# A change to a kernel

A Trainium2 kernel in Tile. Each change is traced through the code before it is run; then its result is given, and at the end why.

## The inputs

From the reference program:

~~~python
D_MODEL = 2048
BATCH = 1
SEQ = 256
DEPTH = 2
N_A_LAYERS = DEPTH // 2
N_B_LAYERS = DEPTH - N_A_LAYERS
CONV_WIDTH = 31
N_HEADS = 16
HEAD_DIM = D_MODEL // N_HEADS
D_FF = -(-(8 * D_MODEL) // (3 * 256)) * 256
BRANCHES = ((128, 1), (512, 4), (2048, 16))
BLOCK = 128
RMS_EPS = 1e-6
LN_EPS = 1e-5
kernel_name = "yoco_conformer_dilated_alibi"
_drawn_inputs = setup_inputs
def setup_inputs(seed: int = 0) -> dict:
    key = jax.random.key(seed)
    ks = jax.random.split(key, 24)
    D, F, W = D_MODEL, D_FF, CONV_WIDTH
    def dense(k, shape, fan_in):
        return jax.random.normal(k, shape, jnp.float32) * (fan_in ** -0.5)
    def gain(k, shape):
        return 1.0 + 0.02 * jax.random.normal(k, shape, jnp.float32)
    def bias(k, shape):
        return 0.02 * jax.random.normal(k, shape, jnp.float32)
    return {
        "x": jax.random.normal(ks[0], (BATCH, SEQ, D), jnp.float32),
        "a_norm_g": gain(ks[1], (N_A_LAYERS, D)),
        "conv_w1": dense(ks[2], (N_A_LAYERS, D, 2 * D), D),
        "conv_b1": bias(ks[3], (N_A_LAYERS, 2 * D)),
        "conv_dw": dense(ks[4], (N_A_LAYERS, W, D), W),
        "conv_dw_b": bias(ks[5], (N_A_LAYERS, D)),
        "conv_ln_g": gain(ks[6], (N_A_LAYERS, D)),
        "conv_ln_b": bias(ks[7], (N_A_LAYERS, D)),
        "conv_w2": dense(ks[8], (N_A_LAYERS, D, D), D),
        "conv_b2": bias(ks[9], (N_A_LAYERS, D)),
        "kv_norm_g": gain(ks[10], (D,)),
        "w_k": dense(ks[11], (D, D), D),
        "w_v": dense(ks[12], (D, D), D),
        "b_norm_g": gain(ks[13], (N_B_LAYERS, D)),
        "w_q": dense(ks[14], (N_B_LAYERS, D, D), D),
        "w_o": dense(ks[15], (N_B_LAYERS, D, D), D),
        "ffn_norm_g": gain(ks[16], (DEPTH, D)),
        "ffn_w_gate": dense(ks[17], (DEPTH, D, F), D),
        "ffn_w_up": dense(ks[18], (DEPTH, D, F), D),
        "ffn_w_down": dense(ks[19], (DEPTH, F, D), F),
        "final_norm_g": gain(ks[20], (D,)),
    }
def setup_inputs(seed=0):
    import zlib
    import numpy as np
    out = dict(_drawn_inputs(seed))
    spreads = {}
    factors = {'a_norm_g': 3.868,
     'conv_b1': 3.753,
     'conv_ln_g': 3.528,
     'conv_ln_b': 4.124,
     'kv_norm_g': 7.289,
     'b_norm_g': 8.0,
     'ffn_norm_g': 3.105,
     'final_norm_g': 2.864}
    for name, (base, spread) in spreads.items():
        noise = np.random.default_rng([zlib.crc32(name.encode()), seed]).standard_normal(out[name].shape)
        drawn = base * np.exp(spread * noise) if base else spread * noise
        out[name] = __import__('jax').numpy.asarray(drawn.astype(out[name].dtype))
    for name, factor in factors.items():
        out[name] = (out[name] * factor).astype(out[name].dtype)
    return out
~~~

## The kernel

This version passes the check below.

~~~python
from contextlib import ExitStack, nullcontext
import numpy as np
import concourse.bass as bass
import concourse.tile as tile
from concourse import mybir
from concourse._compat import with_exitstack
F32 = mybir.dt.float32
F32R = mybir.dt.float32r
AF = mybir.ActivationFunctionType
ALU = mybir.AluOpType
AX = mybir.AxisListType
PSUM = bass.MemoryType.PSUM
P = 128
D = 2048
S = 256
DT = D // P
F = 5632
FT = F // P
NH = 16
TAPS = 31
PAD = TAPS - 1
RMS_EPS = 1e-6
LN_EPS = 1e-5
SCALE = P ** -0.5
SLOPES = [2.0 ** (-8.0 * (h + 1) / NH) for h in range(NH)]
BRANCHES = ((128, 1), (512, 4), (2048, 16))
GK, NB = 4, 256
GKV, NBV = 2, 512
RAW, AHEAD = 4, 2
NATIVE = 4
TAPS_OF = [(6, 0)] * 13 + [(6, 6), (6, 10), (3, 16)]
_VEC = {}
_NV = 0
for _n, _w in (("a_g", DT), ("b1", 2 * DT), ("dw", DT * TAPS), ("dw_b", DT), ("ln_g", DT), ("ln_b", DT),
               ("b2", DT), ("kv_g", DT), ("b_g", DT), ("f0_g", DT), ("f1_g", DT), ("eps", 2)):
    _VEC[_n] = _NV
    _NV += _w
C_ONES, C_ID, C_DIST, C_CNT = 0, P, 2 * P, 5 * P
_NC = 8 * P
def _constants():
    c = np.zeros((P, _NC), np.float32)
    c[:, C_ONES:C_ONES + P] = 1.0 / D
    c[:, C_ID:C_ID + P] = np.eye(P, dtype=np.float32)
    p = np.arange(P)[:, None]
    k = np.arange(P)[None, :]
    for i, (qo, ko) in enumerate(((0, 0), (P, 0), (P, P))):
        dist = (p + qo) - (k + ko)
        cnt = np.zeros((P, P), np.float32)
        for window, dil in BRANCHES:
            cnt += (dist >= 0) & (dist % dil == 0) & (dist <= window)
        c[:, C_DIST + i * P:C_DIST + (i + 1) * P] = np.where(cnt > 0, dist, 1e30)
        c[:, C_CNT + i * P:C_CNT + (i + 1) * P] = cnt
    return c
FIRST, LINE = 16512, 512
def _up(n, k):
    return -(-n // k) * k
def _bc(ap, n):
    return ap.unsqueeze(1).broadcast_to([ap.shape[0], n, ap.shape[1]])
@with_exitstack
def trunk(ctx: ExitStack, tc: tile.TileContext, xT, vec, const, w1, w2, wk, wv, wq, wo, wg0, wu0, wd0, wg1, wu1, wd1, fing, out):
    nc = tc.nc
    fp = ctx.enter_context(tc.tile_pool(name="fp", bufs=1))
    vecs = fp.tile([P, _NV], F32, name="vecs")
    small = {n: [fp.tile([P, 8], F32, name=f"{n}{i}") for i in range(k)] for n, k in (("table", 2), ("rstdn", 1), ("den", 3), ("m", 2), ("ss", 2))}
    turn = dict.fromkeys(small, 0)
    used_b = _up(4 * _NV, 32) + 32 * sum(map(len, small.values()))
    fp.tile([P, (_up(FIRST + used_b, LINE) - FIRST - used_b) // 4], F32, name="fill")
    def little(name, n):
        i = turn[name]
        turn[name] = (i + 1) % len(small[name])
        return small[name][i][:, 0:n]
    cp = ctx.enter_context(tc.tile_pool(name="cp", bufs=1))
    rp = ctx.enter_context(tc.tile_pool(name="rp", bufs=1))
    wp = ctx.enter_context(tc.tile_pool(name="wp", bufs=1))
    sp = ctx.enter_context(tc.tile_pool(name="sp", bufs=2))
    cst = cp.tile([P, _NC], F32, name="cst")
    nc.scalar.dma_start(vecs[:, 0:3 * DT], vec[:, 0:3 * DT])
    ones = cst[:, C_ONES:C_ONES + P]
    ident = cst[:, C_ID:C_ID + P]
    rms_eps, ln_eps = (vecs[:, _VEC["eps"] + i:_VEC["eps"] + i + 1] for i in range(2))
    distm = cst[:, C_DIST:C_DIST + 3 * P]
    cnt = cst[:, C_CNT:C_CNT + 3 * P]
    def v(name, i, n=1):
        o = _VEC[name] + i
        return vecs[:, o:o + n]
    hT = rp.tile([P, DT, S], F32, name="hT")
    def new_x(pool, name, n=DT):
        return pool.tile([P, n, 2, S], F32R, name=name)
    blocks = []
    def plan(w, u, kt_n, gk=GK):
        blocks.extend((w, u, g, gk) for g in range(kt_n // gk))
    TURNS = ((0, 0), (1, 0), (0, 1), (1, 1), (0, 2), (0, 3), (1, 2), (1, 3))
    blocks.extend((w1, u, g, GK) for u, g in TURNS)
    for u in range(2, DT):
        plan(w1, u, DT)
    for g in range(DT // GK):
        blocks.extend((w2, u, g, GK) for u in range(2))
    for u in range(2, DT // 2):
        plan(w2, u, DT)
    for wg, wu, wd in ((wg0, wu0, wd0), (wg1, wu1, wd1)):
        for u in range(FT // 2):
            plan(wg, u, DT)
            plan(wu, u, DT)
        if wd is wd1:
            for c in range(D // NBV):
                plan(wd, c, FT, GKV)
        else:
            for u in range(DT // 2):
                plan(wd, u, FT)
            for c in range(D // NBV):
                plan(wv, c, DT, GKV)
            for w in (wk, wq, wo):
                for u in range(DT // 2):
                    plan(w, u, DT)
    ready = []
    used = [0]
    conv_pool = []
    def emit_block():
        i = len(ready)
        w, u, g, gk = blocks[i]
        shape = [P, gk, GK * NB // gk]
        native = NATIVE if g == 0 and (w is w1 or w is w2 and u < 2) else 0
        if native:
            raw = conv_pool[0].tile(shape, F32, name="rawn", bufs=2)
        else:
            raw = wp.tile(shape, F32, name="raw", bufs=RAW)
        hi = lo = None
        if native < gk:
            hi = wp.tile(shape, F32R, name="whi", bufs=AHEAD + 1)
            lo = wp.tile(shape, F32R, name="wlo", bufs=AHEAD + 1)
        src = w[u, g].rearrange("p (k n) -> p k n", k=gk)
        with_x = w is w1 and u == 0
        step = gk if not with_x else 1 if g == 0 else 2
        for s in range(0, gk, step):
            if with_x:
                load_x(GK * g + s, step)
            part = slice(s, s + step)
            nc.sync.dma_start(raw[:, part, :], src[:, part, :])
            part = slice(max(s, native), s + step)
            if part.start < part.stop:
                nc.scalar.copy(hi[:, part, :], raw[:, part, :])
                eng = nc.gpsimd if (w is w1 and u > 1) or (w is w2 and u < 2 and (u, g) in ((0, 1), (1, 1), (0, 2))) else nc.vector
                eng.tensor_tensor(out=lo[:, part, :], in0=raw[:, part, :], in1=hi[:, part, :].bitcast(F32), op=ALU.subtract)
        ready.append((raw, hi, lo))
        if with_x and g == DT // GK - 1:
            x_loaded()
    def next_block(w, u, g, ahead=AHEAD):
        i = used[0]
        used[0] += 1
        assert blocks[i][:3] == (w, u, g)
        while len(ready) < min(len(blocks), i + 1 + ahead):
            emit_block()
        return ready[i]
    queue = []
    def later(n, fn):
        queue.append([n, fn])
    def tick():
        for e in queue:
            e[0] -= 1
        for e in [e for e in queue if e[0] < 0]:
            queue.remove(e)
            e[1]()
    def flush():
        while queue:
            tick()
    one = ctx.enter_context(tc.tile_pool(name="one", bufs=1, space=PSUM))
    psum = []
    narrow_first = [False]
    def block(bk, x, hi, lo, tiles, kt_n):
        def wide():
            for kt, j, m, ws in tiles:
                nc.tensor.matmul(bk[:, m, :, :], hi[:, j, ws], x[:, kt, :, :], start=kt == 0, stop=kt == kt_n - 1 and m_last,
                                 skip_group_check=True)
        def narrow():
            for kt, j, m, ws in tiles:
                nc.tensor.matmul(bk[:, m, 0, :], lo[:, j, ws], x[:, kt, 0, :], start=False, stop=kt == kt_n - 1 and not m_last,
                                 skip_group_check=True)
        m_last = narrow_first[0] and tiles[0][0] > 0
        for fn in (narrow, wide) if m_last else (wide, narrow):
            fn()
        narrow_first[0] = not m_last
    def bank2():
        return psum[-1].tile([P, 2, 2, S], F32, name="pp", bufs=2)
    def aux(shape):
        return psum[-1].tile(shape, F32, name="aux", bufs=3 if len(psum) > 1 else 5)
    def project(w, u, kt_n, x):
        bk = bank2()
        for g in range(kt_n // GK):
            hi, lo = next_block(w, u, g)[1:]
            block(bk, x, hi, lo, [(g * GK + j, j, m, slice(m * P, (m + 1) * P)) for j in range(GK) for m in range(2)], kt_n)
            tick()
        return bk
    def project_mixed(w, units, x, xf):
        bks = [aux([P, 2, S]) if i else psum[-1].tile([P, 2, S], F32, name="pp", bufs=2) for i in range(len(units))]
        for u, g in TURNS if len(units) > 1 else [(0, g) for g in range(DT // GK)]:
            raw, hi, lo = next_block(w, units[u], g)
            for j in range(GK):
                kt = g * GK + j
                for m in range(2):
                    if kt < NATIVE:
                        passes = ((raw, xf[:, j, :]),)
                    else:
                        passes = ((hi, x[:, kt, 0, :]), (hi, x[:, kt, 1, :]), (lo, x[:, kt, 0, :]))
                    for i, (a, b) in enumerate(passes):
                        nc.tensor.matmul(bks[u][:, m, :], a[:, j, m * P:(m + 1) * P], b, start=kt == 0 and m == 0 and i == 0,
                                         stop=kt == DT - 1 and i == len(passes) - 1, skip_group_check=True)
            tick()
        return bks
    def project_pair(w, xf, x, bks):
        parts = [next_block(w, u, 0, 0)[0] for u in range(2)]
        for s in range(0, GK, 2):
            for bk, raw in zip(bks, parts):
                for kt in (s, s + 1):
                    for m in range(2):
                        nc.tensor.matmul(bk[:, m, 0, :], raw[:, kt, m * P:(m + 1) * P], xf[:, kt, :], start=kt == 0, stop=False,
                                         skip_group_check=True)
            yield
        for g in range(1, DT // GK):
            for u, bk in enumerate(bks):
                hi, lo = next_block(w, u, g, 0)[1:]
                tiles = [(g * GK + j, j, m, slice(m * P, (m + 1) * P)) for j in range(GK) for m in range(2)]
                for wide in ((True, False), (False, True))[u]:
                    for kt, j, m, ws in tiles:
                        if not wide:
                            nc.tensor.matmul(bk[:, m, 0, :], lo[:, j, ws], x[:, kt, 0, :], start=False, stop=False, skip_group_check=True)
                        else:
                            nc.tensor.matmul(bk[:, m, :, :], hi[:, j, ws], x[:, kt, :, :], start=False, stop=kt == DT - 1,
                                             skip_group_check=True)
                yield
    def project_nat(w, c, x, kt_n=DT, done=None):
        n = kt_n // GKV
        held = AHEAD + 1 if done else 0
        if done:
            outs = [aux([P, NBV]) for _ in range(2)]
        else:
            bk = bank2()
            outs = [bk[:, t, :, :].rearrange("p a b -> p (a b)") for t in range(2)]
        def tiles(hi, lo, g, j, t):
            kt = g * GKV + j
            o = outs[t]
            ts = slice(t * P, (t + 1) * P)
            nc.tensor.matmul(o, x[:, kt, 0, ts], hi[:, j, :], start=kt == 0, stop=False)
            nc.tensor.matmul(o, x[:, kt, 0, ts], lo[:, j, :], start=False, stop=False)
            nc.tensor.matmul(o, x[:, kt, 1, ts], hi[:, j, :], start=False, stop=kt == kt_n - 1)
        for g in range(n - held):
            hi, lo = next_block(w, c, g)[1:]
            for j in range(GKV):
                for t in range(2):
                    tiles(hi, lo, g, j, t)
            tick()
        last = []
        for t in range(2) if done else ():
            for g in range(n - held, n):
                if t == 0:
                    last.append(next_block(w, c, g)[1:])
                for j in range(GKV):
                    tiles(*last[g - n + held], g, j, t)
            done(t, outs[t])
        return outs
    def collect(bk, pool, name, bufs):
        t = pool.tile([P, 2, S], F32, name=name, bufs=bufs)
        nc.scalar.copy(t, bk[:, :, 1, :])
        nc.vector.tensor_tensor(out=t, in0=bk[:, :, 0, :], in1=t, op=ALU.add)
        return t
    def split_scaled(x, i, g):
        nc.scalar.activation(x[:, i, 0, :], hT[:, i, :], AF.Identity, scale=g)
        nc.vector.scalar_tensor_tensor(out=x[:, i, 1, :], in0=hT[:, i, :], scalar=g, in1=x[:, i, 0, :].bitcast(F32),
                                       op0=ALU.mult, op1=ALU.subtract)
    def table(func, ins):
        with tc.issue_after(ins):
            nc.scalar.activation(little("table", 1), ones[:, 0:1], func)
    class Norm:
        def __init__(self):
            self.acc = sp.tile([P, 2, S], F32, name="sqacc", bufs=2)
            self.n = 0
        def add(self, pair, square=nc.scalar, add=nc.gpsimd):
            sq = sp.tile([P, 2, S], F32, name="sq") if self.n else self.acc
            if square is nc.scalar:
                nc.scalar.activation(sq, pair, AF.Square)
            else:
                square.tensor_tensor(out=sq, in0=pair, in1=pair, op=ALU.mult)
            if self.n:
                add.tensor_tensor(out=self.acc, in0=self.acc, in1=sq, op=ALU.add)
            self.n += 1
        def rstd(self):
            st = aux([P, S])
            for i in range(2):
                nc.tensor.matmul(st, ones, self.acc[:, i, :], start=i == 0, stop=i == 1)
            r = sp.tile([P, S], F32, name="rstd")
            nc.scalar.activation(r, st, AF.Sqrt, bias=rms_eps)
            nc.vector.reciprocal(r, r)
            self.r = r
        def rstd_nat(self):
            st = aux([P, 2])
            for t in range(2):
                for i in range(2):
                    nc.tensor.matmul(st[:, t:t + 1], self.acc[:, i, t * P:(t + 1) * P], ones[:, 0:1], start=i == 0, stop=i == 1)
            r = little("rstdn", 2)
            nc.scalar.activation(r, st, AF.Sqrt, bias=rms_eps)
            nc.vector.reciprocal(r, r)
            self.rn = r
    def residual(bk, u, bias, norm):
        h2 = hT[:, 2 * u:2 * u + 2, :]
        if bias is None:
            nc.vector.tensor_tensor(out=h2, in0=bk[:, :, 0, :], in1=h2, op=ALU.add)
        else:
            for i in range(2):
                nc.vector.scalar_tensor_tensor(out=h2[:, i, :], in0=bk[:, i, 0, :], scalar=v(bias, 2 * u + i), in1=h2[:, i, :],
                                               op0=ALU.add, op1=ALU.add)
        nc.vector.tensor_tensor(out=h2, in0=bk[:, :, 1, :], in1=h2, op=ALU.add)
        norm.add(h2)
    def out_proj(w, kt_n, x, bias, g, first=()):
        nx = new_x(rp, "x")
        norm = Norm()
        for u in range(DT // 2):
            residual(first[u] if u < len(first) else project(w, u, kt_n, x), u, bias, norm)
            for i in (2 * u, 2 * u + 1):
                split_scaled(nx, i, v(g, i))
        return nx, norm
    x = new_x(rp, "x")
    norm = Norm()
    with tc.tile_pool(name="cv", bufs=1) as cv, tc.tile_pool(name="cvu", bufs=1) as cvu:
        conv_psum = ExitStack()
        psum.append(conv_psum.enter_context(tc.tile_pool(name="psc", bufs=1, space=PSUM)))
        conv_pool.append(cv)
        cT = cv.tile([P, DT, S], F32, name="cT")
        xf = cv.tile([P, NATIVE, S], F32, name="xf")
        diag = cv.tile([P, sum(n for _, n in TAPS_OF), P], F32, name="diag", tag="z")
        up = cvu.tile([P, DT, PAD + S], F32, name="up")
        nc.gpsimd.memset(up[:, :, 0:PAD], 0.0)
        warm = little("table", 1)
        nc.scalar.activation(warm, up[:, 0, 0:1], AF.Identity)
        def load_x(kt, n):
            nc.sync.dma_start(hT[:, kt:kt + n, :], xT[:, kt:kt + n, :])
            for j in range(kt, kt + n):
                if j < NATIVE:
                    nc.vector.tensor_scalar(out=xf[:, j, :], in0=hT[:, j, :], scalar1=v("a_g", j), scalar2=None, op0=ALU.mult)
                else:
                    split_scaled(x, j, v("a_g", j))
        def x_loaded():
            nc.sync.dma_start(cst, const)
            nc.sync.dma_start(vecs[:, 3 * DT:], vec[:, 3 * DT:])
            for j in range(0, DT, 2):
                norm.add(hT[:, j:j + 2, :], *((nc.gpsimd, nc.gpsimd) if j < 4 else (nc.scalar, nc.vector)))
        shift = None
        def glu(bk, j):
            nc.vector.tensor_tensor(out=bk, in0=bk, in1=_bc(norm.r, 2), op=ALU.mult)
            gate = cv.tile([P, S], F32, name="gate", bufs=2)
            sigmoid = nc.scalar.activation(gate, bk[:, 0, :], AF.Sigmoid, bias=v("b1", DT + j))
            nc.vector.scalar_tensor_tensor(out=up[:, j, PAD:], in0=bk[:, 1, :], scalar=v("b1", j), in1=gate, op0=ALU.add, op1=ALU.mult)
            return sigmoid.ins
        on_diag = [(j, k) for j in range(DT) for k in range(TAPS_OF[j][1])]
        n_diag = len(on_diag)
        def set_diag(i):
            j, k = on_diag[i]
            nc.scalar.activation(diag[:, i, :], ident, AF.Copy, scale=v("dw", j * TAPS + k))
        def conv(j):
            n_pool, n_pe = TAPS_OF[j]
            n_vec = TAPS - n_pool - n_pe
            acc = [aux([P, S]) for _ in range(3 if j == DT - 1 else 2)]
            pe_acc = acc[-1]
            begun = n_pe > 0 and j < DT - 1
            parts = []
            leaves = 0
            def tap(k):
                return up[:, j, k:k + S], v("dw", j * TAPS + k)
            def on_pe():
                for k in range(n_pe):
                    nc.tensor.matmul(pe_acc, diag[:, on_diag.index((j, k)), :], tap(k)[0], start=k == 0, stop=k == n_pe - 1)
            def on_vector(k, i):
                win, w = tap(k)
                if i < 2 and not (i and begun):
                    nc.scalar.activation(acc[i], win, AF.Copy, scale=w)
                else:
                    nc.vector.scalar_tensor_tensor(out=acc[i % 2], in0=win, scalar=w, in1=acc[i % 2], op0=ALU.mult, op1=ALU.add)
            def products(lo, hi):
                for k in range(lo, hi):
                    if k % 4 == 0:
                        parts.append(cv.tile([P, 4, S], F32, name="prod", bufs=3))
                    dst = parts[-1][:, k % 4, :]
                    if k == n_pool:
                        nc.scalar.activation(dst, shift, AF.Copy, scale=-1.0)
                    else:
                        win, w = tap(TAPS - n_pool + k)
                        if k == 0:
                            i = nc.scalar.activation(dst, win, AF.Identity, scale=w, bias=v("dw_b", j))
                        else:
                            i = nc.scalar.activation(dst, win, AF.Copy, scale=w)
                        last_product[:] = [i.ins]
            def step(n):
                if n == 0:
                    nonlocal leaves
                    leaves = n_pool + (shift is not None)
                if n == 0 and n_pe:
                    on_pe()
                vector = [i for i in range(n_vec) if i * 4 // n_vec == n]
                if j == DT - 1:
                    for i in vector:
                        on_vector(n_pe + i, i)
                if n < 2:
                    products(*((0, 4) if n == 0 else (4, leaves)))
                if j < DT - 1:
                    for i in vector:
                        on_vector(n_pe + i, i)
                a = parts[0]
                if n == 2:
                    for q in range(4, leaves, 4):
                        m = min(4, leaves - q)
                        nc.gpsimd.tensor_tensor(out=a[:, 0:m, :], in0=a[:, 0:m, :], in1=parts[q // 4][:, 0:m, :], op=ALU.add)
                    for m in (2, 1):
                        nc.gpsimd.tensor_tensor(out=a[:, 0:m, :], in0=a[:, 0:m, :], in1=a[:, m:2 * m, :], op=ALU.add)
                if n == 3:
                    for i, b in enumerate(acc):
                        nc.vector.tensor_tensor(out=cT[:, j, :], in0=b, in1=cT[:, j, :] if i else a[:, 0, :], op=ALU.add)
            return step
        def set_shift():
            nonlocal shift
            st = aux([P, S])
            nc.tensor.matmul(st, ones, cT[:, 0, :], start=True, stop=True)
            shift = cv.tile([P, S], F32, name="shift")
            nc.scalar.activation(shift, st, AF.Copy, scale=float(DT))
        last_product = []
        st = one.tile([P, 2, S], F32, name="st", tag="one")
        left = []
        sqa = []
        def stats(j):
            if j in (0, DT - 3, DT - 2, DT - 1):
                sq = cv.tile([P, S], F32, name=f"sq{j}", bufs=1)
                nc.scalar.activation(sq, cT[:, j, :], AF.Square)
                if j == 0:
                    sqa.append(sq)
            else:
                sq = cv.tile([P, S], F32, name="sq", bufs=2)
                nc.scalar.activation(sq, cT[:, j, :], AF.Square)
                nc.gpsimd.tensor_tensor(out=sqa[0], in0=sqa[0], in1=sq, op=ALU.add)
            nc.tensor.matmul(st[:, 0, :], ones, cT[:, j, :], start=j == 0, stop=j == DT - 1, skip_group_check=True)
            if j == DT - 3:
                nc.tensor.matmul(st[:, 1, :], ones, sqa[0], start=False, stop=False, skip_group_check=True)
            if j >= DT - 3:
                nc.tensor.matmul(st[:, 1, :], ones, sq, start=False, stop=j == DT - 1, skip_group_check=True)
        for j in range(DT):
            if j == 0:
                first = project_mixed(w1, (0, 1), x, xf)
            bk = first[j] if j < 2 else project_mixed(w1, (j,), x, xf)[0]
            if j == 0:
                norm.rstd()
                later(6, set_shift)
                later(8, lambda: nc.gpsimd.tensor_tensor(out=cT[:, 0:3, :], in0=cT[:, 0:3, :], in1=_bc(shift, 3), op=ALU.subtract))
            with tc.high_priority():
                sigmoid = glu(bk, j)
            step = conv(j)
            for n in range(4):
                later(n, lambda step=step, n=n: step(n))
            if 4 <= j < 13:
                with tc.issue_after(sigmoid):
                    for k in range((j - 4) * n_diag // 9, (j - 3) * n_diag // 9):
                        set_diag(k)
            if j < DT - 3:
                later(12, lambda j=j: stats(j))
            else:
                left.append(j)
        flush()
        table(AF.Sqrt, last_product[-1])
        for _ in range(3):
            emit_block()
        for j in left:
            stats(j)
        conv_psum.close()
        psum.append(ctx.enter_context(tc.tile_pool(name="ps", bufs=1, space=PSUM)))
        z = cv.tile([P, DT, 2, S], F32R, name="z", tag="z")
        bks = [bank2(), bank2()]
        pair = project_pair(w2, cT, z, bks)
        with tc.manual_schedule(engines={mybir.EngineType.Activation, mybir.EngineType.DVE, mybir.EngineType.Pool}):
            mu = cv.tile([P, S], F32, name="mu")
            rl = sp.tile([P, S], F32, name="rstd")
            groups = [(0, 1), (1, 1)] + [(j, 2) for j in range(2, DT, 2)]
            def centred(j, n, eng, m):
                c2 = cT[:, j:j + n, :]
                eng.tensor_tensor(out=c2, in0=c2, in1=_bc(m, n), op=ALU.subtract)
            def scaled(j, n):
                c2 = cT[:, j:j + n, :]
                nc.vector.tensor_tensor(out=c2, in0=c2, in1=_bc(st[:, 1, :], n), op=ALU.mult)
                for q in range(j, j + n):
                    nc.scalar.activation(cT[:, q, :], cT[:, q, :], AF.Silu, bias=v("ln_b", q), scale=v("ln_g", q))
            def parted(j, n):
                nc.vector.tensor_copy(z[:, j:j + n, 0, :], cT[:, j:j + n, :])
                nc.vector.tensor_tensor(out=z[:, j:j + n, 1, :], in0=cT[:, j:j + n, :], in1=z[:, j:j + n, 0, :].bitcast(F32), op=ALU.subtract)
            nc.scalar.activation(rl, st[:, 0, :], AF.Square)
            nc.scalar.copy(mu, st[:, 0, :])
            centred(*groups[0], nc.vector, st[:, 0, :])
            nc.vector.tensor_tensor(out=rl, in0=st[:, 1, :], in1=rl, op=ALU.subtract)
            nc.scalar.activation(rl, rl, AF.Sqrt, bias=ln_eps)
            centred(*groups[1], nc.vector, st[:, 0, :])
            for j, n in groups[5:]:
                centred(j, n, nc.gpsimd, mu)
            nc.vector.reciprocal(st[:, 1, :], rl)
            for i, (j, n) in enumerate(groups):
                if 2 <= i < 5:
                    centred(j, n, nc.vector, st[:, 0, :])
                scaled(j, n)
                if j in (1, 2):
                    next(pair)
                if j >= 8:
                    parted(j - 4, 2)
                if j == 10:
                    next(pair)
                    next(pair)
            emit_block()
            parted(12, 2)
            next(pair)
            parted(14, 2)
            next(pair)
            emit_block()
            emit_block()
            next(pair)
            next(pair)
            parted(0, 2)
            parted(2, 2)
        x, norm = out_proj(w2, DT, z, "b2", "f0_g", bks)
    silu = []
    def ffn_hidden(ff, wg, wu, x, norm):
        hid = new_x(ff, "hid", FT)
        for u in range(FT // 2):
            if u == 0:
                later(1, norm.rstd)
            bg = project(wg, u, DT, x)
            t = collect(bg, ff, "t", 4)
            nc.gpsimd.tensor_tensor(out=t, in0=t, in1=_bc(norm.r, 2), op=ALU.mult)
            silu.append(nc.scalar.activation(t, t, AF.Silu).ins)
            nc.gpsimd.tensor_tensor(out=t, in0=t, in1=_bc(norm.r, 2), op=ALU.mult)
            o = collect(project(wu, u, DT, x), ff, "t", 4)
            nc.vector.tensor_tensor(out=o, in0=o, in1=t, op=ALU.mult)
            nc.scalar.copy(hid[:, 2 * u:2 * u + 2, 0, :], o)
            nc.gpsimd.tensor_tensor(out=hid[:, 2 * u:2 * u + 2, 1, :], in0=o, in1=hid[:, 2 * u:2 * u + 2, 0, :].bitcast(F32),
                                    op=ALU.subtract)
        return hid
    with tc.tile_pool(name="ff", bufs=1) as ff:
        x, norm = out_proj(wd0, FT, ffn_hidden(ff, wg0, wu0, x, norm), None, "kv_g")
    with tc.tile_pool(name="at", bufs=1) as ap:
        vn = ap.tile([P, 2, D], F32, name="vn")
        kT = ap.tile([P, DT, S], F32, name="kT")
        o = new_x(ap, "o")
        def head(h, q):
            e = ap.tile([P, 3 * P], F32, name="e", bufs=3)
            den = little("den", 2)
            pT = ap.tile([P, 3, P], F32, name="pT", bufs=2)
            halves = ((0, slice(0, P)), (1, slice(P, 3 * P)))
            def weights():
                sc = aux([P, 3 * P])
                nc.tensor.matmul(sc[:, 0:P], q[:, 0:P], kT[:, h, 0:P], start=True, stop=True)
                nc.tensor.matmul(sc[:, P:3 * P], q[:, P:S], kT[:, h, :], start=True, stop=True)
                nc.vector.scalar_tensor_tensor(out=e, in0=distm, scalar=-SLOPES[h] / SCALE, in1=sc, op0=ALU.mult, op1=ALU.add)
                m = little("m", 2)
                for t, sl in halves:
                    nc.vector.tensor_reduce(out=m[:, t:t + 1], in_=e[:, sl], axis=AX.X, op=ALU.max)
                nc.vector.tensor_scalar(out=m, in0=m, scalar1=-SCALE, scalar2=None, op0=ALU.mult)
                for t, sl in halves:
                    nc.scalar.activation(e[:, sl], e[:, sl], AF.Exp, bias=m[:, t:t + 1], scale=SCALE)
                for t, sl in halves:
                    nc.vector.scalar_tensor_tensor(out=e[:, sl], in0=e[:, sl], scalar=1.0, in1=cnt[:, sl], op0=ALU.mult,
                                                   op1=ALU.mult, accum_out=den[:, t:t + 1])
                nc.vector.reciprocal(den, den)
                for t, sl in halves:
                    nc.scalar.activation(e[:, sl], e[:, sl], AF.Identity, scale=den[:, t:t + 1])
            def transpose():
                pt = one.tile([P, 3, P], F32, name="pt", tag="one")
                for a in range(3):
                    nc.tensor.transpose(pt[:, a, :], e[:, a * P:(a + 1) * P], ident)
                nc.scalar.copy(pT, pt)
            def values():
                po = aux([P, S])
                nc.tensor.matmul(po, vn[:, 0, h * P:(h + 1) * P], pT[:, 0:2, :], start=True, stop=False)
                nc.tensor.matmul(po[:, P:S], vn[:, 1, h * P:(h + 1) * P], pT[:, 2, :], start=False, stop=True)
                nc.scalar.copy(o[:, h, 0, :], po)
                nc.vector.tensor_tensor(out=o[:, h, 1, :], in0=po, in1=o[:, h, 0, :].bitcast(F32), op=ALU.subtract)
            for n, fn in zip((1, 3, 4) if h < NH - 2 else (0, 1, 2), (weights, transpose, values)):
                later(n, fn)
        later(1, norm.rstd)
        later(1, norm.rstd_nat)
        for c in range(D // NBV):
            bk = project_nat(wv, c, x)
            for t in range(2):
                nc.scalar.activation(vn[:, t, c * NBV:(c + 1) * NBV], bk[t], AF.Identity,
                                     scale=norm.rn[:, t:t + 1])
        for u in range(DT // 2):
            if u == DT // 2 - 1:
                for j in range(DT):
                    later(j // GK, lambda j=j: split_scaled(x, j, v("b_g", j)))
            t = collect(project(wk, u, DT, x), ap, "t", 3)
            nc.gpsimd.tensor_tensor(out=kT[:, 2 * u:2 * u + 2, :], in0=t, in1=_bc(norm.r, 2), op=ALU.mult)
        for u in range(DT // 2):
            qT = collect(project(wq, u, DT, x), ap, "t", 3)
            nc.vector.tensor_tensor(out=qT, in0=qT, in1=_bc(norm.r, 2), op=ALU.mult)
            for i in range(2):
                head(2 * u + i, qT[:, i, :])
        x, norm = out_proj(wo, DT, o, None, "f1_g")
    with tc.tile_pool(name="ff", bufs=1) as ff:
        hid = ffn_hidden(ff, wg1, wu1, x, norm)
        table(AF.Sqrt, silu[-1])
        both = new_x(rp, "x").bitcast(F32).rearrange("p t a s -> p (t a s)").rearrange("p (i t n) -> p i t n", i=2, t=2)
        hn, on = both[:, 0, :, :], both[:, 1, :, :]
        ss = [little("ss", 8) for t in range(2)]
        gain = []
        for c in range(D // NBV):
            gain.append(ff.tile([P, 2, S], F32, name="t", bufs=4).rearrange("p a b -> p (a b)"))
            nc.scalar.dma_start(gain[c], fing[:, c * NBV:(c + 1) * NBV])
        def turn_over(i, t):
            pt = aux([P, 4, P])
            for a in range(4):
                nc.tensor.transpose(pt[:, a, :], hT[:, 4 * i + a, t * P:(t + 1) * P], ident)
            nc.scalar.copy(hn[:, t, 4 * i * P:4 * (i + 1) * P], pt.rearrange("p a b -> p (a b)"))
        for i in range(DT // 4):
            for t in range(2):
                later(2 * i + t, lambda i=i, t=t: turn_over(i, t))
        def add(c, t, p):
            cs = slice(c * NBV, (c + 1) * NBV)
            nc.vector.tensor_tensor(out=hn[:, t, cs], in0=p, in1=hn[:, t, cs], op=ALU.add)
            nc.vector.scalar_tensor_tensor(out=on[:, t, cs], in0=hn[:, t, cs], scalar=1.0, in1=hn[:, t, cs], op0=ALU.mult, op1=ALU.mult,
                                           accum_out=ss[t][:, c:c + 1])
            if c < D // NBV - 1:
                nc.gpsimd.tensor_tensor(out=on[:, t, cs], in0=hn[:, t, cs], in1=gain[c], op=ALU.mult)
        for c in range(D // NBV - 1):
            bk = project_nat(wd1, c, hid, FT)
            for t in range(2):
                add(c, t, bk[t])
        for t in range(2):
            r = ss[t][:, 4:5]
            nc.vector.tensor_reduce(out=r, in_=ss[t][:, 0:3], axis=AX.X, op=ALU.add)
            nc.vector.tensor_scalar(out=r, in0=r, scalar1=1.0 / D, scalar2=RMS_EPS, op0=ALU.mult, op1=ALU.add)
        def done(t, p):
            c = D // NBV - 1
            add(c, t, p)
            r = ss[t][:, 5:6]
            nc.scalar.activation(r, ss[t][:, c:c + 1], AF.Sqrt, scale=1.0 / D, bias=ss[t][:, 4:5])
            nc.vector.reciprocal(r, r)
            for i, eng in ((0, nc.scalar), (2, nc.vector), (1, nc.scalar), (3, nc.vector)):
                cs = slice(i * NBV, (i + 1) * NBV)
                if i == c:
                    nc.vector.scalar_tensor_tensor(out=on[:, t, cs], in0=hn[:, t, cs], scalar=r, in1=gain[c], op0=ALU.mult, op1=ALU.mult)
                elif eng is nc.scalar:
                    nc.scalar.activation(on[:, t, cs], on[:, t, cs], AF.Identity, scale=r)
                else:
                    nc.vector.tensor_scalar(out=on[:, t, cs], in0=on[:, t, cs], scalar1=r, scalar2=None, op0=ALU.mult)
                (nc.scalar if eng is nc.scalar else nc.sync).dma_start(out[t, :, cs], on[:, t, cs])
        project_nat(wd1, D // NBV - 1, hid, FT, done)
def _rows(a):
    return np.ascontiguousarray(a.reshape(-1, P).T)
def _blocks(w, gk=GK, nb=NB):
    k, n = w.shape
    b = w.reshape(k // (gk * P), gk, P, n // nb, nb).transpose(3, 0, 2, 1, 4)
    return np.ascontiguousarray(b).reshape(n // nb, k // (gk * P), P, gk * nb)
def _layout(x, a_norm_g, conv_w1, conv_b1, conv_dw, conv_dw_b, conv_ln_g, conv_ln_b, conv_w2, conv_b2, kv_norm_g,
            w_k, w_v, b_norm_g, w_q, w_o, ffn_norm_g, ffn_w_gate, ffn_w_up, ffn_w_down, final_norm_g):
    dw = conv_dw[0].reshape(TAPS, DT, P).transpose(2, 1, 0).reshape(P, DT * TAPS)
    parts = [_rows(a_norm_g[0]), _rows(conv_b1[0]), dw, _rows(conv_dw_b[0]), _rows(conv_ln_g[0]), _rows(conv_ln_b[0]),
             _rows(conv_b2[0]), _rows(kv_norm_g), _rows(b_norm_g[0]), _rows(ffn_norm_g[0]), _rows(ffn_norm_g[1]),
             np.broadcast_to(np.float32([RMS_EPS, LN_EPS]), (P, 2))]
    w1 = conv_w1[0].reshape(D, 2, DT, P)[:, ::-1].transpose(0, 2, 1, 3).reshape(D, 2 * D)
    return {
        "xT": np.ascontiguousarray(x[0].T.reshape(DT, P, S).transpose(1, 0, 2)),
        "vec": np.ascontiguousarray(np.concatenate(parts, axis=1)),
        "const": _constants(),
        "w1": _blocks(w1), "w2": _blocks(conv_w2[0]), "wk": _blocks(w_k), "wv": _blocks(w_v, GKV, NBV), "wq": _blocks(w_q[0]),
        "wo": _blocks(w_o[0]),
        "wg0": _blocks(ffn_w_gate[0]), "wu0": _blocks(ffn_w_up[0]), "wd0": _blocks(ffn_w_down[0]),
        "wg1": _blocks(ffn_w_gate[1]), "wu1": _blocks(ffn_w_up[1]), "wd1": _blocks(ffn_w_down[1], GKV, NBV),
        "fing": np.ascontiguousarray(np.broadcast_to(final_norm_g, (P, D))),
    }
def kernel(**inputs):
    import concourse.bacc as bacc
    from concourse.bass_utils import run_bass_kernel_spmd
    arrays = _layout(**{n: np.asarray(a) for n, a in inputs.items()})
    nc = bacc.Bacc("TRN2", target_bir_lowering=False, num_devices=1)
    args = [nc.dram_tensor(n, a.shape, mybir.dt.from_np(a.dtype), kind="ExternalInput").ap() for n, a in arrays.items()]
    o = nc.dram_tensor("out", (2, P, D), F32, kind="ExternalOutput").ap()
    with tile.TileContext(nc) as tc:
        trunk(tc, *args, o)
    r = run_bass_kernel_spmd(nc, [arrays], core_ids=[0])
    got = r.results[0]["out"]
    return np.ascontiguousarray(got).reshape(1, S, D)
~~~

## The check

Each version is built for the chip and then run in the instruction-level simulator with its race detector on. The run must end, and the outputs must be finite and agree with the reference within bounds. A version can fail by a data race, a semaphore race, a deadlock, NaN or inf, wrong values, a read of memory that it has not written, or a refusal by the build. The simulator fills memory that was never written with NaN and refuses most reads of bytes that still belong to an earlier tile. Tile gives a tile its slot at its first write; tiles of one tag take their slots in the order in which the code first writes them, while other ready work may be reordered; a deadlock over slots is found when the kernel is built.

## Change 1, to the kernel above

~~~diff
--- before.py
+++ after.py
@@ -205,7 +205,8 @@
                         nc.tensor.matmul(bks[u][:, m, :], a[:, j, m * P:(m + 1) * P], b, start=kt == 0 and m == 0 and i == 0,
                                          stop=kt == DT - 1 and i == len(passes) - 1, skip_group_check=True)
             tick()
-        return bks
+            if g == DT // GK - 1:
+                yield bks[u]
     def project_pair(w, xf, x, bks):
         parts = [next_block(w, u, 0, 0)[0] for u in range(2)]
         for s in range(0, GK, 2):
@@ -439,14 +440,14 @@
             if j >= DT - 3:
                 nc.tensor.matmul(st[:, 1, :], ones, sq, start=False, stop=j == DT - 1, skip_group_check=True)
         for j in range(DT):
-            if j == 0:
-                first = project_mixed(w1, (0, 1), x, xf)
-            bk = first[j] if j < 2 else project_mixed(w1, (j,), x, xf)[0]
+            if j != 1:
+                product = project_mixed(w1, (j, j + 1) if j == 0 else (j,), x, xf)
+            bk = next(product)
             if j == 0:
                 norm.rstd()
                 later(6, set_shift)
-                later(8, lambda: nc.gpsimd.tensor_tensor(out=cT[:, 0:3, :], in0=cT[:, 0:3, :], in1=_bc(shift, 3), op=ALU.subtract))
-            with tc.high_priority():
+                later(8, lambda: nc.gpsimd.tensor_tensor(out=cT[:, 0:2, :], in0=cT[:, 0:2, :], in1=_bc(shift, 2), op=ALU.subtract))
+            with tc.high_priority() if j != 1 else nullcontext():
                 sigmoid = glu(bk, j)
             step = conv(j)
             for n in range(4):
~~~

### Trace

1. Hunks in the diff's order.
 - `project_mixed`: `return bks` becomes `if g == DT // GK - 1: yield bks[u]`, after `tick()`. It touches the PSUM tags `pp` and `aux`, and the moment at which deferred work fires.
 - Loop head: `product = project_mixed(...)` for `j != 1`, then `bk = next(product)` for every j.
 - Shift fix-up: `cT[:, 0:3, :]` becomes `cT[:, 0:2, :]`, with `_bc(shift, 2)`.
 - `glu`: `tc.high_priority()` except at j = 1, where `nullcontext()` is used.

2. Generator trips. At j = 0 the units are (0, 1) and TURNS is (0,0), (1,0), (0,1), (1,1), (0,2), (0,3), (1,2), (1,3). The g == 3 test first holds at the sixth turn, with u = 0, so `bks[0]` is yielded. At j = 1 the same `product` resumes, runs (1,2) and (1,3), and yields `bks[1]`. At j = 2 and at j = 15 a fresh generator runs (0,0) to (0,3) and yields `bks[0]`. Is any yield early? Unit 0 has had all four groups at (0,3), its kt = 15 included. Each accumulator is complete when yielded. Abandoning a generator after its last yield leaves no code unrun, because nothing follows the loop.

3. Block order. `next_block` asserts `blocks[i][:3] == (w, u, g)`. The calls still follow TURNS, then u = 2 onward, because no other consumer of blocks runs between the two `next` calls: glu, conv, rstd and stats take none. The assertion holds. For rings, index 7 emits index 9; the hi/lo sequence is 2,3,4,5,6,7,9 over three buffers, so index 9 reuses block 5's slot. Block 5 is (0,3), consumed before the yield. `rawn` at index 8 reuses index 0's slot, also consumed. Both waits point backward.

4. Inputs of the earlier rstd. `norm.rstd()` now stands before (1,2). Its operands are `ones` and `rms_eps`, both loaded in `x_loaded`, and `norm.acc`. `x_loaded` fires when block (0,3), index 5, is emitted, which is at use of index 3. All those writes precede the first yield in the code, and dependencies order them.

5. Tick arithmetic, which the new yield changes. An entry `later(n, ...)` fires on the (n+1)-th tick. Count ticks after the first yield as 1, 2, and so on.
 - Before the change there were no ticks between j = 0 and j = 1, so j = 2 owned ticks 1-4. Conv 0 and conv 1 ran on 1-4, conv 2 on 5-8, shift on 7, and the fix-up on 9.
 - After it, j = 1 owns ticks 1 and 2, j = 2 owns 3-6, j = 3 owns 7-10. Conv 0 runs on 1-4, conv 1 on 3-6, conv 2 on 7-10, conv 3 on 11-14. `set_shift` still fires on 7 and the fix-up on 9.

6. Does each cT tile get exactly one shift? `step` at n = 0 sets `leaves = n_pool + (shift is not None)`. Conv 0 (tick 1) and conv 1 (tick 3) see None and get leaves = 6. Conv 2's step 0 falls on tick 7, the same tick as `set_shift`. `tick` walks the queue in order, and `set_shift` was appended at j = 0, before conv 2's entries. Hence `shift` is set first and conv 2 gets leaves = 7. On tick 8 `products(4, 7)` writes k = 4, 5 as taps and k = 6 == n_pool as `-shift`. Conv 3 and later take `-shift` as their last leaf too. So tiles 0 and 1 need the fix-up and tile 2 must not have it: `0:2` is exactly right.

7. Is the fix-up late enough, and early enough? Conv 0 writes cT[0] on tick 4, conv 1 writes cT[1] on tick 6, and the fix-up fires on 9. `set_shift` reads unshifted cT[0] on tick 7. `stats(0)` is queued with 12 and fires on 13; `stats(1)` fires on 2 + 13 = 15. Both read shifted data. `stats(0)` still comes first, so its `start=True` opens the `st` bank and `sqa` exists before `stats(1)` adds to it. Closed.

8. The fix-up's operands: `cT[:, 0:2, :]` is [128, 2, 256] and `_bc(shift, 2)` is [128, 2, 256], both in SBUF. The Trainium skill bars GpSimd from PSUM, which this call does not touch, and the passing version before the change already issued this subtract on GpSimd, so the engine is legal. `shift` is written by the activation in `set_shift` before both of its readers.

9. `aux` slots. Five buffers of 2 KiB, plus two `pp` and one `one`, make 8 banks. First-write order is bks[1], rstd's st, conv 0's two, conv 1's two, shift's st, conv 2's two. Can the sixth wait on something later? By conv 1's step 0 (tick 3) rstd's st has been read, and bks[1] has been consumed by `glu(1)` after tick 2. Conv 0's accumulators are read on tick 4 and need no new aux slot to finish. Shift's st needs only cT[0]; conv 2's two come after conv 1's reads on tick 6. No cycle over slots appears.

10. `prod` has three buffers. Conv 0 takes two on ticks 1 and 2, conv 1 takes the third on tick 3. Conv 1's second, on tick 4, can take the slot of conv 0's second, whose last read is conv 0's step 2 on tick 3, queued ahead. Conv 2 starts on 7, after conv 1 ends on 6. Pressure is lower than with both convs on the same ticks.

11. New overlap in PSUM: glu 0 rewrites `bks[0]` in place by VectorE while PE accumulates (1,2) and (1,3) into `bks[1]`. The first is a `pp` bank and the second an `aux` bank, so the collision rule on one bank and quadrant is not met. rstd's matmul with `start` clears bits only in its own bank, as the Trainium skill limits a `first_mm` zero region to the output's 2 KiB bank. The interrupted sum in `bks[1]` keeps its bits.

12. Engine order. Conv 0's ScalarE products may stand before the hi copy of block 9. They wait on `up[0]`, which needs `bks[0]` and `norm.r`, both from earlier work; neither needs block 9. PE's rstd matmul ahead of (1,2) waits on squares that need no PE result. No circular wait.

13. Priority at j = 1: `nullcontext` is imported on the first line, and the conditional expression yields a valid context manager. `sigmoid` is assigned either way. Priority changes order among ready work only, since Tile keeps the dependencies.

14. Later trips. For j ≥ 2 the distance from queuing to firing is unchanged, four ticks per project. `set_diag` still runs for j 4 to 12, before conv 13's `on_pe`. `left` holds 13, 14 and 15, and `flush` drains the queue before they are used.

15. Weighing. The riskiest new access is conv 2's read of `shift` on ticks 7 and 8, together with the narrowed fix-up. It closes on the queue order in `tick`: `set_shift` fires ahead of conv 2's step 0. Slot rings, banks and block order also close. The forecast is a pass, with residual risk only in the scheduler's slot handling.

Verdict before the run: it passes the check (chance of passing: 92 in 100).

### Result

The version passed the check.

## Why change 1 passed

A near version read memory that it had not written, or went out of bounds:

~~~text
RuntimeError: Attempt to read data for sbuf tensor cT_99 (id: 21) accessed memory that's partially uninitialized
~~~

From that version to this one:

~~~diff
--- before.py
+++ after.py
@@ -447,6 +447,6 @@
                 norm.rstd()
                 later(6, set_shift)
-                later(8, lambda: nc.gpsimd.tensor_tensor(out=cT[:, 0:3, :], in0=cT[:, 0:3, :], in1=_bc(shift, 3), op=ALU.subtract))
-            with tc.high_priority():
+                later(8, lambda: nc.gpsimd.tensor_tensor(out=cT[:, 0:2, :], in0=cT[:, 0:2, :], in1=_bc(shift, 2), op=ALU.subtract))
+            with tc.high_priority() if j != 1 else nullcontext():
                 sigmoid = glu(bk, j)
             step = conv(j)
~~~

The place that could break is the fix-up of `cT`. With the generator, j = 1 owns two ticks of its own, so conv 2's four steps fire on ticks 7 to 10 after the first yield. The fix-up, queued with `later(8, ...)`, fires on tick 9. `cT[:, 2, :]` is first written in conv 2's `if n == 3:` step, on tick 10.

The near version keeps `cT[:, 0:3, :]`. On tick 9 it reads tile 2 a tick before its first write, which is the message's "sbuf tensor cT_99 ... partially uninitialized": tiles 0 and 1 are written on ticks 4 and 6, tile 2 is not. The message names the tensor and not the instruction; the tick count supplies that. The narrowed `cT[:, 0:2, :]` removes the read.

Tile 2 needs no fix-up: `set_shift`, queued at j = 0, stands before conv 2's step 0 in the queue on tick 7, so `leaves = n_pool + (shift is not None)` counts the extra leaf and conv 2 subtracts the shift itself. Before the change conv 2 ran on ticks 5 to 8, ahead of the fix-up on 9, and began before the shift existed, so `0:3` was right there.

The rule comes from the code's queue and the message. The other differing line, the priority at j = 1, changes order only and does not explain the message.

On a chip. No chip run of this version is shown, and a pass in the simulator leaves that open.

The trace in hindsight. Steps 5 to 7 decided it: fix-up on tick 9, conv 2 on 7 to 10, shift set ahead of conv 2's first step. Step 6 gives the double subtraction as the reason for `0:2`; the unwritten read, which the near version met, follows from step 5's ticks but is not stated.

Step 3 holds. The hi/lo order 2, 3, 4, 5, 6, 7, 9 over three buffers gives index 7 the slot of index 4 and index 9 the slot of index 5. Index 5 is (0,3), consumed before the first yield.

The pass settles the doubts over slots and build deadlock in steps 9, 10 and 12 for this build.

To carry over. When a change moves a consumer between ticks of a deferred-work queue, recount for each queued range operation which slices are already written when it fires, and which producers already see the flag it stands in for.
